# A change to a kernel

A Trainium2 kernel in Tile. Each change is traced through the code before it is run; then its result is given, and at the end why.

## The inputs

From the reference program:

~~~python
D_MODEL = 1024
BATCH = 1
SEQ = 512
DEPTH = 2
N_MIXERS = 2
N_HGRN_LAYERS = (DEPTH + 1) // 2
N_DSA_LAYERS = DEPTH // 2
HGRN_EXPAND = 128
HGRN_HEADS = D_MODEL // HGRN_EXPAND
HGRN_DK = HGRN_EXPAND
HGRN_DV = D_MODEL // HGRN_HEADS
HGRN_CHUNK = 32
ATT_HEADS = 16
ATT_HEAD_DIM = D_MODEL // ATT_HEADS
ATT_KV_HEADS = 2
ATT_GROUP = ATT_HEADS // ATT_KV_HEADS
IDX_HEADS = 8
IDX_HEAD_DIM = 64
TOPK_MAX = 256
Q_BLOCK = 128
DSA_SPLITS = (ATT_HEADS * ATT_HEAD_DIM, ATT_KV_HEADS * ATT_HEAD_DIM, ATT_KV_HEADS * ATT_HEAD_DIM,
              IDX_HEADS * IDX_HEAD_DIM, IDX_HEAD_DIM, IDX_HEADS)
DSA_IN_WIDTH = sum(DSA_SPLITS)
REL_BUCKETS = 32
REL_MAX_DIST = 128
D_FF = 2816
CONV_WIDTH = 3
EPS = 1e-6
NEG_BIG = -1e30
TINY = 1e-30
kernel_name = "hybrid_hgrn2_dsa_convffn_trunk"
_drawn_inputs = setup_inputs
def setup_inputs(seed: int = 0) -> dict:
    key = jax.random.key(seed)
    ks = jax.random.split(key, 16)
    D = D_MODEL
    def dense(k, shape, fan_in):
        return jax.random.normal(k, shape, jnp.float32) * fan_in ** -0.5
    return {
        "x": jax.random.normal(ks[0], (BATCH, SEQ, D), jnp.float32),
        "attn_norm": 1.0 + 0.05 * jax.random.normal(ks[1], (DEPTH, D), jnp.float32),
        "ffn_norm": 1.0 + 0.05 * jax.random.normal(ks[2], (DEPTH, D), jnp.float32),
        "hgrn_w_in": dense(ks[3], (N_HGRN_LAYERS, D, 4 * D), D),
        "hgrn_w_out": dense(ks[4], (N_HGRN_LAYERS, D, D), D),
        "hgrn_gate_norm": 1.0 + 0.05 * jax.random.normal(ks[5], (N_HGRN_LAYERS, HGRN_DV), jnp.float32),
        "hgrn_lower_bounds": 0.1 * jax.random.normal(ks[6], (N_HGRN_LAYERS, D), jnp.float32),
        "dsa_w_in": dense(ks[7], (N_DSA_LAYERS, D, DSA_IN_WIDTH), D),
        "dsa_w_out": dense(ks[8], (N_DSA_LAYERS, D, D), D),
        "rel_bias": 0.1 * jax.random.normal(ks[9], (REL_BUCKETS, ATT_HEADS), jnp.float32),
        "ffn_w_up": dense(ks[10], (DEPTH, D, 2 * D_FF), D),
        "ffn_conv_w": dense(ks[11], (DEPTH, CONV_WIDTH, 2 * D_FF), CONV_WIDTH),
        "ffn_conv_b": 0.01 * jax.random.normal(ks[12], (DEPTH, 2 * D_FF), jnp.float32),
        "ffn_w_down": dense(ks[13], (DEPTH, D_FF, D), D_FF),
        "final_norm": 1.0 + 0.05 * jax.random.normal(ks[14], (D,), jnp.float32),
    }
def setup_inputs(seed=0):
    import zlib
    import numpy as np
    out = dict(_drawn_inputs(seed))
    spreads = {}
    factors = {'rel_bias': 5.201, 'ffn_conv_b': 4.448}
    for name, (base, spread) in spreads.items():
        noise = np.random.default_rng([zlib.crc32(name.encode()), seed]).standard_normal(out[name].shape)
        drawn = base * np.exp(spread * noise) if base else spread * noise
        out[name] = __import__('jax').numpy.asarray(drawn.astype(out[name].dtype))
    for name, factor in factors.items():
        out[name] = (out[name] * factor).astype(out[name].dtype)
    return out
~~~

## The kernel

This version passes the check below. Parts that the changes do not touch are left out, as marked.

~~~python
from contextlib import ExitStack
import concourse.bass as bass
import concourse.tile as tile
from concourse import mybir
from concourse._compat import with_exitstack
from concourse.masks import make_identity
F32 = mybir.dt.float32
F32R = mybir.dt.float32r
BF16 = mybir.dt.bfloat16
U8 = mybir.dt.uint8
AF = mybir.ActivationFunctionType
ALU = mybir.AluOpType
PSUM = bass.MemoryType.PSUM
DRAM = bass.MemoryType.DRAM
P = 128
D = 1024
T = 512
KB = D // P
TT = T // P
EPS = 1e-6
NEG = -1e30
TINY = 1e-30
DFF = 2816
FB = DFF // P
NH = 8
AH = 16
BAND = 384
LEVELS = (4, 8, 16)
REL_BUCKETS = 32
REL_MAX = 128
START, RATE, LEV = 3.8, 0.55, 1.25
@with_exitstack
def trunk(ctx: ExitStack, tc: tile.TileContext, xT, vecs, convs, hgrn_w_in, hgrn_w_out, dsa_w_in, dsa_w_out,
          rel_bias, ffn_w_up, ffn_w_down, c_masks, c_onehot, out, dbg=None, stop=99):
    nc = tc.nc
    dbg = dbg or {}
    ctx.enter_context(tc.manual_schedule(engines={mybir.EngineType.PE}))
    const = ctx.enter_context(tc.tile_pool(name="const", bufs=1))
    wraw = ctx.enter_context(tc.tile_pool(name="wraw", bufs=3))
    wsp = ctx.enter_context(tc.tile_pool(name="wsp", bufs=3))
    ps = ctx.enter_context(tc.tile_pool(name="ps", bufs=8, space=PSUM))
    dram = ctx.enter_context(tc.tile_pool(name="dram", bufs=1, space=DRAM))
    def bank(name):
        return ps.tile([P, 512], F32, name=name, tag="bank")
    def show(key, ap):
        if key in dbg:
            nc.sync.dma_start(dbg[key], ap)
    xp = ctx.enter_context(tc.tile_pool(name="xp", bufs=1))
    hT = xp.tile([P, KB, T], F32, name="hT")
    xh = xp.tile([P, KB, T], F32R, name="xh")
    xl = xp.tile([P, KB, T], F32R, name="xl")
    nrm = ctx.enter_context(tc.tile_pool(name="nrm", bufs=2))
    cols = const.tile([P, 49], F32, name="cols")
    nc.scalar.dma_start(cols, vecs)
    gn_col = cols[:, 48:49]
    ident = const.tile([P, P], F32, name="ident")
    make_identity(nc, ident)
    convc = const.tile([P, 2, 4, 2 * FB], F32, name="convc")
    ones = const.tile([P, 2], F32, name="ones")
    nc.vector.memset(ones, 1.0)
    warm = const.tile([P, 2], F32, name="warm")
    nc.scalar.activation(warm, ones, AF.Exp)
    half = const.tile([P, 4], F32, name="half")
    nc.gpsimd.memset(half, -0.5)
    ones_r = const.tile([P, P], F32R, name="ones_r")
    nc.vector.memset(ones_r.bitcast(F32), 1.0)
    wb = bank("wb")
    for _ in range(8):
        nc.tensor.matmul(wb, ones_r, ones_r[:, None, :].to_broadcast([P, 4, P]), start=True, stop=True)
    rstd_c = const.tile([P, TT], F32, name="rstd_c")
    rstd_r = const.tile([P, T], F32, name="rstd_r")
    far = const.tile([P, AH], F32, name="far")
    sqa = const.tile([P, T], F32, name="sqa")
    Z = dram.tile([AH, P, BAND], F32, name="Z")
    def gain(base, k):
        return cols[:, base + k:base + k + 1]
    def late_constants():
        yield 6.0
        raw = wraw.tile([P, 1024], F32, name="wr", tag="wr")
# ... lines 80 to 82 left out
        for i in range(3):
            nc.vector.tensor_copy(pairs[:, i], mk[:, None, i * 64:i * 64 + 64].to_broadcast([P, TT, 64]))
        nc.scalar.dma_start(convc.rearrange("p l w b -> p (l w b)"), convs)
        nc.scalar.dma_start(far, bass.AP(tensor=rel_bias.tensor, offset=rel_bias.offset + (REL_BUCKETS - 1) * AH,
                                         ap=[[0, P], [1, AH]]))
        rb, oneh = raw[:REL_BUCKETS, 1000:1000 + AH], raw[:REL_BUCKETS, 576:576 + BAND]
        nc.scalar.dma_start(rb, rel_bias)
        nc.scalar.dma_start(oneh, c_onehot)
        yield 6.0
        pz = bank("pz")
        nc.tensor.matmul(pz[:AH, :BAND], rb, oneh, start=True, stop=True)
        bz = mk[:AH, :BAND]
        nc.vector.tensor_copy(bz[:, :256], pz[:AH, :256])
        nc.vector.memset(bz[:, 256:], NEG)
        nc.scalar.dma_start(Z, bz[:, None, :].to_broadcast([AH, P, BAND]))
    def split_gain(base, k):
        nc.scalar.activation(xh[:, k, :], hT[:, k, :], AF.Copy, scale=gain(base, k))
        nc.vector.scalar_tensor_tensor(xl[:, k, :], hT[:, k, :], gain(base, k), xh[:, k, :].bitcast(F32),
                                       op0=ALU.mult, op1=ALU.subtract)
    lo_engine = [nc.vector]
    def split(dst_h, dst_l, src, lo=nc.vector, hi=None):
        if hi:
            hi.tensor_copy(dst_h, src)
        else:
            nc.scalar.activation(dst_h, src, AF.Copy)
        lo.tensor_tensor(dst_l, src, dst_h.bitcast(F32), op=ALU.subtract)
    def wunit(src, nk, n, first=False, dst=None):
        raw = wraw.tile([P, 1024], F32, name="wr", tag="wr")
        rv = raw[:, :nk * n].rearrange("p (k n) -> p k n", k=nk)
        nc.sync.dma_start(rv, src.rearrange("(k p) n -> p k n", p=P))
        if dst:
            hi, lo = (a.rearrange("p a b -> p (a b)") for a in dst)
        else:
            hi = wsp.tile([P, 1024], F32R, name="whi", tag="whi")
            lo = wsp.tile([P, 1024], F32R, name="wlo", tag="wlo")
        split(hi[:, :nk * n], lo[:, :nk * n], raw[:, :nk * n], lo_engine[0], nc.vector if first else None)
        return (hi[:, :nk * n].rearrange("p (k n) -> p k n", k=nk),
                lo[:, :nk * n].rearrange("p (k n) -> p k n", k=nk))
    def mm3(o, ah, al, bh, bl, start, stop):
        nc.tensor.matmul(o, ah, bh, start=start, stop=False)
        nc.tensor.matmul(o, ah, bl, start=False, stop=False)
        nc.tensor.matmul(o, al, bh, start=False, stop=stop)
    def proj_T(w, c0, n=P, hook=None):
        wh, wl = wunit(w[:, c0:c0 + n], KB, n)
        o = bank("pj")
        for k in range(KB):
            mm3(o[:n], wh[:, k, :], wl[:, k, :], xh[:, k, :], xl[:, k, :], k == 0, k == KB - 1)
            yield 0.65
            if hook and k in hook:
                hook[k]()
        return o
    side, done = [], set()
    def add_side(gen, rate=1.0):
        side.append([gen, rate, 0.0])
    def step(e):
        c = next(e[0], None)
        if c is None:
            side.remove(e)
        else:
            e[2] -= c
    def weave(gen):
        for c in gen:
            for e in list(side):
                e[2] += c * e[1]
                while e in side and e[2] > 0:
                    step(e)
    def drain(until=lambda: False):
        while side and not until():
            step(side[0])
            side.append(side.pop(0)) if side else None
    def square(n, pool=None):
        if n == 0:
            nc.scalar.activation(sqa, hT[:, n, :], AF.Square)
        else:
            sq = pool.tile([P, T], F32, name="sq", tag="tmp", bufs=3) if pool else nrm.tile([P, T], F32, name="sq", bufs=1)
            nc.scalar.activation(sq, hT[:, n, :], AF.Square)
            (nc.gpsimd if pool else nc.vector).tensor_tensor(sqa, sqa, sq, op=ALU.add)
    def after_block(base, n):
        if base is not None:
            split_gain(base, n)
        square(n)
        if base is None:
            add_side(turn_out(n))
    def turn_out(n):
        nc.scalar.activation(hT[:, n, :], hT[:, n, :], AF.Copy, scale=gain(40, n))
        yield 4.0 + 1.2 * (n % 4)
        pt = bank("pt")
        for t in range(TT):
            nc.tensor.transpose(pt[:, t * P:(t + 1) * P], hT[:, n, t * P:(t + 1) * P], ident)
        nc.scalar.activation(hT[:, n, :], pt, AF.Copy)
        yield 0.5
    def norm_chain(wait=3.6):
# ... lines 175 to 178 left out
        dg = nrm.tile([P, T], F32, name="sq", bufs=1).rearrange("p (a b) -> p a b", b=P)
        ms = nrm.tile([P, TT], F32, name="ms")
# ... lines 181 to 192 left out
    def rows():
        assert f"rows{len(norms)}" in done
        return rstd_r
    def out_proj(w, nk, bh, bl, base, need=None, pre=(), groups=((0, 4), (4, 2), (6, 1), (7, 1))):
        pre = list(pre)
        for n0, nn in groups:
            acc = [bank("px") for _ in range(nn)]
            step_k = 8 // nn
            for k0 in range(0, nk, step_k):
                kn = min(step_k, nk - k0)
                wh, wl = pre.pop(0) if pre else wunit(w[k0 * P:(k0 + kn) * P, n0 * P:(n0 + nn) * P], kn, nn * P)
                for kk in range(kn):
                    k = k0 + kk
                    if need:
                        need(k)
                    for n in range(nn):
                        mm3(acc[n], wh[:, kk, n * P:(n + 1) * P], wl[:, kk, n * P:(n + 1) * P],
                            bh[:, k, :], bl[:, k, :], k == 0, k == nk - 1)
                        yield 0.65
            for n in range(nn):
                nc.vector.tensor_tensor(hT[:, n0 + n, :], acc[n], hT[:, n0 + n, :], op=ALU.add)
                after_block(base, n0 + n)
    def last_blocks(w, nk, bh, bl):
        parts = []
        for hf in range(2):
# ... lines 218 to 234 left out
    def leave(hf, n, acc, cs):
        h, s2 = hT[:, 6 + n, cs], nrm.tile([P, T], F32, name="sq", bufs=1)[:, :256]
# ... lines 237 to 244 left out
        pt, pq = leaving[hf], leaving["pq", hf]
# ... lines 246 to 254 left out
        ms = nrm.tile([P, TT], F32, name="ms")
# ... lines 256 to 265 left out
    def ffn(l, next_base):
        with tc.tile_pool(name=f"ff{l}", bufs=1) as fp, tc.tile_pool(name=f"fw{l}", bufs=2) as fw:
            ah = fp.tile([P, FB, T], F32R, name="ah")
            al = fp.tile([P, FB, T], F32R, name="al")
            ub = [fp.tile([P, T + 2], F32, name=f"ub{i}") for i in range(4)]
            for u in ub:
                nc.gpsimd.memset(u[:, 0:2], 0.0)
            def conv(o, b, i):
                u = ub[i]
                nc.vector.tensor_tensor(u[:, 2:], o, rows(), op=ALU.mult)
                c = fw.tile([P, T], F32, name="c", bufs=4)
                cc = [convc[:, l, w, b:b + 1] for w in range(4)]
                nc.scalar.activation(c, u[:, 2:], AF.Identity, scale=cc[2], bias=cc[3])
                nc.vector.scalar_tensor_tensor(c, u[:, 1:T + 1], cc[1], c, op0=ALU.mult, op1=ALU.add)
                nc.vector.scalar_tensor_tensor(c, u[:, 0:T], cc[0], c, op0=ALU.mult, op1=ALU.add)
                return c
            def finish(j, pg, pu):
                g = conv(pg, j, (2 * j) % 4)
                nc.scalar.activation(g, g, AF.Silu)
                u = conv(pu, FB + j, (2 * j + 1) % 4)
                nc.vector.tensor_tensor(g, g, u, op=ALU.mult)
                split(ah[:, j, :], al[:, j, :], g)
            def up():
                pend = None
                for j in range(FB):
                    pg = yield from proj_T(ffn_w_up[l], j * P)
                    if pend:
                        finish(*pend)
                    pu = yield from proj_T(ffn_w_up[l], DFF + j * P)
                    pend = (j, pg, pu)
                yield 0
                finish(*pend)
# ... lines 298 to 307 left out
    hg = sh.enter_context(tc.tile_pool(name="hg", bufs=1))
    hw = sh.enter_context(tc.tile_pool(name="hw", bufs=2))
    masks = hg.tile([P, len(LEVELS), P], U8, name="masks")
    pairs = hg.tile([P, 3, TT, 64], U8, name="pairs")
    vN = hg.tile([P, TT, D], F32, name="vN")
    oh = hg.tile([P, NH, T], F32R, name="oh")
    ol = hg.tile([P, NH, T], F32R, name="ol")
    lb_e = hg.tile([P, NH], F32, name="lb_e")
    lb = hg.tile([P, NH], F32, name="lb")
    omlb = hg.tile([P, NH], F32, name="omlb")
    lbr = hg.tile([P, NH], F32, name="lbr")
    bl = cols[:, 32:40]
    def lower_bound():
        nc.vector.tensor_tensor(lb_e, bl, bl, op=ALU.subtract)
        nc.scalar.activation(lb_e, lb_e, AF.Exp)
        nc.vector.reciprocal(lbr, lb_e)
        nc.vector.tensor_tensor(lb_e, lb_e, lbr, op=ALU.mult)
        nc.vector.tensor_tensor(lb, lb_e, lb_e, op=ALU.subtract)
        nc.vector.tensor_scalar(omlb, lb, -1.0, 1.0, op0=ALU.mult, op1=ALU.add)
# ... lines 327 to 362 left out
    def values_out():
        for t in range(TT):
            nc.scalar.activation(vN[:, t, :512], vacc[t], AF.Copy, scale=rstd_c[:, t:t + 1])
    heads = {}
    def fq(h):
        hs = slice(h, h + 1)
        pf = yield from proj_T(w_in, D + h * P)
        f = hw.tile([P, T], F32, name="f", bufs=3)
        k = hw.tile([P, T], F32, name="k", bufs=3)
        def forget():
            fr = hw.tile([P, T], F32, name="fr", tag="tmp", bufs=3)
            nc.vector.tensor_tensor(fr, pf, rows(), op=ALU.mult)
            nc.scalar.activation(f, fr, AF.Sigmoid)
            nc.scalar.activation(k, fr, AF.Sigmoid, scale=-1.0)
            nc.vector.tensor_scalar(f, f, omlb[:, hs], lb[:, hs], op0=ALU.mult, op1=ALU.add)
            nc.vector.tensor_scalar(f, f, TINY, None, op0=ALU.max)
            nc.vector.tensor_scalar(k, k, omlb[:, hs], None, op0=ALU.mult)
            if h == 0:
                values_out()
        pq = yield from proj_T(w_in, h * P, hook={3: forget})
        q = hw.tile([P, T], F32, name="q", bufs=3)
        nc.vector.tensor_tensor(q, pq, rows(), op=ALU.mult)
        heads[h] = [q, f, k]
    def gate(h):
        pg = yield from proj_T(w_in, 3 * D + h * P)
        g = hw.tile([P, T], F32, name="g")
        nc.vector.tensor_tensor(g, pg, rows(), op=ALU.mult)
        gs = hw.tile([P, T], F32, name="gs", tag="tmp", bufs=3)
        nc.scalar.activation(gs, g, AF.Sigmoid)
        nc.gpsimd.tensor_tensor(g, g, gs, op=ALU.mult)
        heads[h].append(g)
    def recur(h):
        q, f, k = heads[h]
        Sd = hw.tile([P, TT, P], F32, name="Sd")
        S1 = hw.tile([P, 2, P], F32, name="S1")
        S2 = hw.tile([P, 2, 256], F32, name="S2")
        qf = hw.tile([P, T], F32, name="qf")
        nc.vector.tensor_tensor(qf, q, f, op=ALU.mult)
        w = [hw.tile([P, T], F32, name=f"w{i}", tag="tmp", bufs=3) for i in range(3)]
        q2, k2, f2 = (a.rearrange("p (n two) -> p n two", two=2) for a in (qf, k, f))
        q4, k4 = (a.rearrange("p (n four) -> p n four", four=4) for a in (qf, k))
        ftree = hw.tile([P, T], F32, name="ftree")
# ... lines 405 to 429 left out
        wp = []
        for i, n in enumerate((512, 512, 256)):
            wh = hw.tile([P, n], F32R, name=f"wh{i}", bufs=1)
            wl = hw.tile([P, n], F32R, name=f"wl{i}", bufs=1)
# ... lines 434 to 452 left out
        while m < T:
# ... lines 454 to 474 left out
            if m in (16, 32):
                kc = hw.tile([P, 256], F32, name="kc")
# ... lines 477 to 505 left out
        sq = hw.tile([P, P], F32, name="sqo")
        so = hw.tile([P, TT], F32, name="so")
# ... lines 508 to 510 left out
        ro = hw.tile([P, TT], F32, name="ro")
        nc.gpsimd.tensor_tensor(ro, so, half, op=ALU.pow)
        y = hw.tile([P, TT, P], F32, name="y")
# ... lines 514 to 518 left out
        pt = bank("pt")
# ... lines 520 to 523 left out
        nc.vector.scalar_tensor_tensor(g, pt, gn_col, g, op0=ALU.mult, op1=ALU.mult)
# ... lines 525 to 539 left out
    def need(k):
        drain(lambda: k in done)
    weave(out_proj(hgrn_w_out[0], KB, oh, ol, 16, need))
    assert not side
    show("oh", oh.bitcast(F32))
    sh.close()
    show("h1", hT)
    if stop <= 1:
        return
    ffn(0, 8)
    show("h2", hT)
    if stop <= 2:
        return
    w_in = dsa_w_in[0]
    O_K, O_V, O_QI = D, D + P, D + 2 * P
    O_KI = O_QI + 512
    with ExitStack() as sx:
        ds_ = sx.enter_context(tc.tile_pool(name="ds", bufs=1))
        bias = ds_.tile([P, AH, T], F32, name="bias")
        qh = ds_.tile([P, KB, T], F32R, name="qh")
        ql = ds_.tile([P, KB, T], F32R, name="ql")
        kh = [ds_.tile([P, T], F32R, name=f"kh{i}") for i in range(2)]
        kl = [ds_.tile([P, T], F32R, name=f"kl{i}") for i in range(2)]
        rows2 = (slice(0, 64), slice(64, 128))
        def stack(b, src, lo):
            a, c = qh[:, b, :], ql[:, b, :]
            top_, bot = rows2
            nc.scalar.activation(a[top_], src[top_], AF.Copy)
            nc.scalar.activation(c[bot], src[bot], AF.Copy)
            lo.tensor_tensor(a[bot], src[top_], a[top_].bitcast(F32), op=ALU.subtract)
            lo.tensor_tensor(c[top_], src[bot], c[bot].bitcast(F32), op=ALU.subtract)
        vh = ds_.tile([P, 3, 2, 192], F32R, name="vh")
        vl = ds_.tile([P, 3, 2, 192], F32R, name="vl")
        vf = ds_.tile([P, 3, 2, 192], F32, name="vf")
        sel = [None] + [ds_.tile([P, (t + 1) * P], BF16, name=f"sel{t}") for t in range(1, TT)]
        identb = ds_.tile([P, P], BF16, name="identb")
        wN = ds_.tile([P, TT, 8], F32, name="wN")
        scs = ds_.tile([P, 9 * P], F32, name="scs")
        sc = [None, scs[:, 7 * P:], scs[:, 4 * P:7 * P], scs[:, :4 * P]]
        m8 = ds_.tile([P, TT, 8], F32, name="m8")
        with ExitStack() as sy:
            iy = sx.enter_context(tc.tile_pool(name="iy", bufs=1))
            ix = sy.enter_context(tc.tile_pool(name="ix", bufs=1))
            ki_h = ix.tile([P, T], F32R, name="ki_h")
            ki_l = ix.tile([P, T], F32R, name="ki_l")
            def scaled(o, n=P, c=1.0):
                tmp = iy.tile([P, T], F32, name="tmp")
                if n < P:
                    nc.vector.tensor_tensor(tmp[:n], o[:n], rows()[:n], op=ALU.mult)
                    return tmp
                nc.scalar.activation(tmp[:n], o[:n], AF.Copy, scale=c)
                nc.gpsimd.tensor_tensor(tmp[:n], tmp[:n], rows()[:n], op=ALU.mult)
                return tmp
            kw = []
            def kw_evac(o):
                tmp = scaled(o, 72)
                for r in (slice(0, 64), slice(64, 128)):
                    nc.scalar.activation(ki_h[r], tmp[:64], AF.Copy)
                nc.vector.tensor_tensor(ki_l[:64], tmp[:64], ki_h[:64].bitcast(F32), op=ALU.subtract)
                nc.vector.tensor_tensor(ki_l[64:], tmp[:64], ki_h[:64].bitcast(F32), op=ALU.subtract)
                kw.append(tmp)
            def kw_weights():
                tmp = kw.pop()
                pw = bank("pw")
                for t in range(TT):
                    nc.tensor.transpose(pw[:, t * 72:(t + 1) * 72], tmp[:72, t * P:(t + 1) * P], ident[:72, :72])
                for t in range(TT):
                    nc.vector.tensor_scalar(wN[:, t, :], pw[:, t * 72 + 64:(t + 1) * 72], 8 ** -0.5 * 64 ** -0.5,
                                            rstd_c[:, t:t + 1], op0=ALU.mult, op1=ALU.mult)
            def setup():
                yield 7.0
                nc.sync.dma_start(bias[:, :, 256:],
                                  bass.AP(tensor=Z.tensor, offset=Z.offset + 127,
                                          ap=[[BAND - 1, P], [P * BAND, AH], [1, 256]]))
                nc.vector.tensor_copy(identb, ident)
                for a in (vh.bitcast(F32), vl.bitcast(F32), vf):
                    nc.gpsimd.memset(a, 0.0)
                for h in range(0, AH, 4):
                    nc.scalar.activation(bias[:, h:h + 4, :256], far[:, h:h + 4, None].to_broadcast([P, 4, 256]), AF.Copy)
                    yield 3.0
            def head_in():
                pk = yield from proj_T(w_in, O_KI, 72)
                for b in range(4):
                    o = yield from proj_T(w_in, O_QI + b * P,
                                          hook=({7: lambda: kw_evac(pk)}, {2: kw_weights}, None, None)[b])
                    lo_engine[0] = nc.gpsimd
                    stack(4 + b, o, nc.vector)
            def dots():
                for t in range(1, TT):
                    w = (t + 1) * P
                    ts_ = slice(t * P, (t + 1) * P)
                    for b in range(4):
                        o = [bank("pi") for _ in range(2)]
                        for r in (slice(0, P), None):
                            for e in range(2):
                                r_ = r or rows2[e]
                                nc.tensor.matmul(o[e][:, :w], (qh, ql)[e][r_, 4 + b, ts_], (ki_h if r else ki_l)[r_, :w],
                                                 start=bool(r), stop=not r)
                        yield 0.22 * (t + 1)
                        for e in range(2):
                            i = 2 * b + e
                            if i == 0:
                                nc.vector.tensor_scalar(sc[t], o[e][:, :w], 0.0, wN[:, t, 0:1],
                                                        op0=ALU.max, op1=ALU.mult)
                            else:
                                r_ = ix.tile([P, T], F32, name="relu", bufs=2)
                                nc.scalar.activation(r_[:, :w], o[e][:, :w], AF.Relu)
                                nc.vector.scalar_tensor_tensor(sc[t], r_[:, :w], wN[:, t, i:i + 1], sc[t],
                                                               op0=ALU.mult, op1=ALU.add)
                    nc.gpsimd.affine_select(sc[t][:, w - P:], sc[t][:, w - P:], pattern=[[-1, P]], base=0,
                                            channel_multiplier=1, compare_op=ALU.is_ge, fill=NEG)
                    done.add(f"sc{t}")
                    if t == 1:
                        add_side(top((1,)), 0.4)
            def top(ts):
                while any(f"sc{t}" not in done for t in ts):
                    yield 0.5
                for r in range(16):
                    for t in ts:
                        nc.vector.max(m8[:, t, :], sc[t])
                    for t in ts:
                        nc.vector.match_replace(sc[t], m8[:, t, :], sc[t], -3e38)
                    yield sum(2 * (0.065 + (t + 1) * P / 960) for t in ts)
                for t in ts:
                    nc.vector.tensor_scalar(sel[t], sc[t], -2e38, NEG, op0=ALU.is_gt, op1=ALU.mult)
                    done.add(f"sel{t}")
                if 3 not in ts:
                    add_side(top((2, 3)), 0.55)
            def k_out(pk):
                tmp = scaled(pk)
                for g in range(2):
                    r, r_ = rows2[g], rows2[1 - g]
                    split(kh[g][r], kl[g][r], tmp[r], nc.gpsimd)
                    nc.scalar.activation(kh[g][r_], kh[g][r].bitcast(F32), AF.Copy)
                    nc.scalar.activation(kl[g][r_], kl[g][r].bitcast(F32), AF.Copy)
            def v_out():
                tmp = kw.pop()
                pt = bank("pt")
                for s in range(TT):
                    nc.tensor.transpose(pt[:, s * P:(s + 1) * P], tmp[:, s * P:(s + 1) * P], ident)
                ptv = pt.rearrange("p (s g c) -> p s g c", s=TT, g=2)
                split(vh[:, :, :, 64:128], vl[:, :, :, 64:128], ptv[:, :3])
                nc.scalar.activation(vf[:, :2, :, 64:128], ptv[:, :2], AF.Copy)
                nc.scalar.activation(vf[:, 2, :, 64:128], ptv[:, 3], AF.Copy)
            def rest_in():
                pk = yield from proj_T(w_in, O_K)
                pv = yield from proj_T(w_in, O_V, hook={3: lambda: k_out(pk)})
                for b in range(KB):
                    lo_engine[0] = nc.vector if b >= 6 else nc.gpsimd
                    o = yield from proj_T(w_in, b * P, hook={3: lambda: kw.append(scaled(pv)), 7: v_out}
                                          if b == 0 else None)
                    tmp = scaled(o, P, 0.125)
                    stack(b, tmp, nc.gpsimd)
                    done.add(f"q{b}")
                done.add("q8")
            add_side(norm_chain())
            add_side(setup())
# ... lines 697 to 699 left out
            for c in rest:
                weave([c])
                if "q1" in done and "sc3" in done:
                    break
        at = sx.enter_context(tc.tile_pool(name="at", bufs=2))
        pth = xh.rearrange("p k t -> p (k t)")
        ptl = xl.rearrange("p k t -> p (k t)")
        p3s = at.tile([P, 1280], F32, name="p3s", bufs=1)
        probs = {}
        def masked(b, e):
            return scs[:, e * T:e * T + T]
        def mask3(b):
            if b < KB and f"m{b}" not in done:
                done.add(f"m{b}")
                for e in range(2):
                    nc.gpsimd.tensor_tensor(masked(b, e), bias[:, 2 * b + e, :], sel[3], op=ALU.add)
        def scores(u):
            hf, b = u
            g = b // 4
            tiles = (2 * hf, 2 * hf + 1)
            if hf == 0:
                pb = [bank("pl") for _ in range(2)]
                ps_ = {(t, e): pb[e][:, t * 256:t * 256 + 256] for t in tiles for e in range(2)}
            else:
                ps_ = {}
            mx = [at.tile([P, 2], F32, name="mx", bufs=6) for e in range(2)]
            L = [[None, None], [None, None]]
            def products(t):
                w = (t + 1) * P
                wp = max(w, 256)
                ts_ = slice(t * P, t * P + P)
                if hf:
                    for e in range(2):
                        ps_[t, e] = bank("pl")
                if t == 3:
                    mask3(b)
                elif t:
                    for e in range(2):
                        nc.tensor.matmul(ps_[t, e][:, :w], identb, sel[t], start=True, stop=False)
                for k_, r in ((kh, None), (kl, rows2)):
                    for e in range(2):
                        r_ = r[e] if r else slice(0, P)
                        nc.tensor.matmul(ps_[t, e][:, :wp], (qh, ql)[e][r_, b, ts_], k_[g][r_, :wp],
                                         start=t in (0, 3) and k_ is kh, stop=k_ is kl)
            def biased(j, t):
                w = (t + 1) * P
                for e in range(2):
                    L[e][j] = at.tile([P, 384 + j * P], F32, name=f"L{j}", bufs=4)
                    nc.vector.tensor_tensor_reduce(L[e][j][:, :w], ps_[t, e][:, :w],
                                                   masked(b, e) if t == 3 else bias[:, 2 * b + e, (3 - t) * P:],
                                                   scale=1.0,
                                                   scalar=-3e38, op0=ALU.add, op1=ALU.max,
                                                   accum_out=mx[e][:, j:j + 1])
            for j, t in enumerate(tiles):
                products(t)
                if hf:
                    biased(j, t)
                yield 1.2 * max(t, 1) / 3
            if hf == 0:
                for j, t in enumerate(tiles):
                    biased(j, t)
            for e in range(2):
                nm = at.tile([P, 2], F32, name="nm", bufs=4)
                sm = at.tile([P, 2], F32, name="sm", bufs=4)
                rs = at.tile([P, 2], F32, name="rs", bufs=4)
                nc.vector.tensor_scalar(nm, mx[e], -1.0, None, op0=ALU.mult)
                for j, t in enumerate(tiles):
                    l = L[e][j][:, :(t + 1) * P]
                    nc.scalar.activation(l, l, AF.Exp, bias=nm[:, j:j + 1], accum_out=sm[:, j:j + 1])
                nc.vector.reciprocal(rs, sm)
                for j, t in enumerate(tiles):
                    l = L[e][j][:, :(t + 1) * P]
                    if t == 3:
                        nc.gpsimd.tensor_tensor(l, l, rs[:, j:j + 1].to_broadcast([P, T]), op=ALU.mult)
                    else:
                        nc.vector.tensor_scalar(l, l, rs[:, j:j + 1], None, op0=ALU.mult)
            probs[u] = L
            if {"sel3", "q8"} <= done:
                later = [c for f, c in units[units.index(u) + 1:] if f]
                mask3(later[0] if later else KB)
        def mixv(u):
            hf, b = u
            kv = b // 4
            L = probs.pop(u)
            ns = 2 * hf + 1
            pf = []
            slots = []
            for e in range(2):
                slot = slots_used[0] % 4 * 768
                slots_used[0] += 1
                slots.append(slot)
                if hf:
                    p3 = p3s[:, 768 + slot // 6:768 + slot // 6 + P]
                else:
                    p3 = p3s[:, e * 384:e * 384 + 384]
                for s0 in range(0, ns + 1, 2):
                    pt = bank("pt")
                    for s in (s0, s0 + 1):
                        for j in range(2):
                            if s < ns or j == 1:
                                c = (s - s0) * 256 + (j * P if s < ns else 0)
                                nc.tensor.transpose(pt[:, c:c + P], L[e][j][:, s * P:(s + 1) * P], ident)
                    n = 256 * min(2, ns - s0)
                    c = slice(slot + s0 * 256, slot + s0 * 256 + n)
                    if hf == 0:
                        nc.scalar.activation(p3, pt[:, :384], AF.Copy)
                    else:
                        split(pth[:, c], ptl[:, c], pt[:, :n])
                        if s0 + 1 == ns:
                            nc.scalar.activation(p3, pt[:, 256:384], AF.Copy)
                    yield 0.4
                pf.append(p3)
            yield None
            o = bank("pav")
            for e in range(2):
                c = slice(64, 192) if e == 0 else slice(0, 128)
                if hf == 0:
                    nc.tensor.matmul(o[:, :256], vf[:, 0, kv, c], pf[e][:, :256], start=e == 0, stop=False)
                    yield 0.43
                else:
                    for s in range(ns):
                        sl = slice(slots[e] + s * 256, slots[e] + s * 256 + 256)
                        mm3(o[:, :256], vh[:, s, kv, c], vl[:, s, kv, c], pth[:, sl], ptl[:, sl],
                            e == 0 and s == 0, False)
                        yield 0.33
                nc.tensor.matmul(o[:, P:256], vf[:, 1 + hf, kv, c], pf[e][:, -P:], start=False, stop=e == 1)
                yield 0.22
            c = slice(hf * 256, hf * 256 + 256)
            split(qh[:, b, c], ql[:, b, c], o[:, :256])
        slots_used = [0]
        units = [(0, b) for b in range(6)]
        for b in range(KB):
            units += [(1, b)] + ([(0, 6 + b)] if b < 2 else [])
        DEPTH = 2
        def attend():
            late = ()
            for i in range(-DEPTH, len(units) + 1):
                if i == 0:
                    yield 5.0
                m = mixv(units[i]) if 0 <= i < len(units) else iter(())
                for c in m:
                    if c is None:
                        break
                    yield c
                if i == len(units) - 1:
                    prefetch()
                if i + DEPTH < len(units):
                    hf, b = units[i + DEPTH]
                    while ("sel3" if hf else "sel1") not in done or f"q{KB if hf else min(b + 2, KB)}" not in done:
                        yield 0.3
                    yield from scores((hf, b))
                yield from late
                late = ()
                if i >= 0 and i < len(units):
                    if units[i][0]:
                        late = m
# ... lines 856 to 858 left out
        def prefetch():
            pre.append(wunit(dsa_w_out[0][:2 * P, :4 * P], 2, 4 * P))
            pre.append(wunit(dsa_w_out[0][2 * P:4 * P, :4 * P], 2, 4 * P))
        att = attend()
        add_side(att, 1.5)
        weave(rest)
        lo_engine[0] = nc.vector
        side[:] = [e for e in side if e[0] is not att]
        weave(att)
        assert not side
        show("oT", qh.bitcast(F32))
        weave(out_proj(dsa_w_out[0], KB, qh, ql, 24, pre=pre))
    show("h3", hT)
    if stop <= 3:
        return
    ffn(1, None)
    drain()
def laid_out(i):
    import numpy as np
    rows = [i["attn_norm"].reshape(-1, P), i["ffn_norm"].reshape(-1, P), i["hgrn_lower_bounds"].reshape(-1, P),
            i["final_norm"].reshape(-1, P), i["hgrn_gate_norm"].reshape(-1, P)]
    conv = np.concatenate([i["ffn_conv_w"], i["ffn_conv_b"][:, None]], 1).reshape(-1, P)
    a = {"xT": i["x"][0].T.reshape(KB, P, T).transpose(1, 0, 2), "vecs": np.concatenate(rows).T, "convs": conv.T}
    for n in ("hgrn_w_in", "hgrn_w_out", "dsa_w_in", "dsa_w_out", "rel_bias", "ffn_w_up", "ffn_w_down"):
        a[n] = i[n]
    return {n: np.ascontiguousarray(v) for n, v in a.items()}
def constants():
    import math
    import numpy as np
    i = np.arange(P)
    masks = np.zeros((P, len(LEVELS), P), np.float32)
    for l, m in enumerate(LEVELS):
        s, t = i[:, None] // m, i[None, :] // m
        masks[:, l, :] = (s % 2 == 0) & (t == s + 1)
# ... lines 893 to 901 left out
    onehot = (bucket[None, :] == np.arange(REL_BUCKETS)[:, None]).astype(np.float32)
    return {"c_masks": masks, "c_onehot": onehot}
def kernel(**inputs):
    import numpy as np
# ... lines 906 to 909 left out
    for name, a in {**laid_out({n: np.asarray(v) for n, v in inputs.items()}), **constants()}.items():
        arrays[f"in_{name}_dram"] = a
        args.append(nc.dram_tensor(f"in_{name}_dram", a.shape, mybir.dt.from_np(a.dtype), kind="ExternalInput").ap())
    args.append(nc.dram_tensor("out_0_dram", (1, T, D), F32, kind="ExternalOutput").ap())
# ... lines 914 to 918 left out
~~~

## The check

Each version is built for the chip and then run in the instruction-level simulator with its race detector on. The run must end, and the outputs must be finite and agree with the reference within bounds. A version can fail by a data race, a semaphore race, a deadlock, NaN or inf, wrong values, a read of memory that it has not written, or a refusal by the build. The simulator fills memory that was never written with NaN and refuses most reads of bytes that still belong to an earlier tile. Tile gives a tile its slot at its first write; tiles of one tag take their slots in the order in which the code first writes them, while other ready work may be reordered; a deadlock over slots is found when the kernel is built.

## Change 1, to the kernel above

~~~diff
--- before.py
+++ after.py
@@ -29,6 +29,13 @@
 REL_BUCKETS = 32
 REL_MAX = 128
 START, RATE, LEV = 3.8, 0.55, 1.25
+class Halves:
+    def __getitem__(self, at):
+        p, k, c = at
+        n = KB // 2
+        if isinstance(k, slice):
+            return self.tiles[k.start // n][p, k.start % n:k.start % n + k.stop - k.start, c]
+        return self.tiles[k // n][p, k % n, c]
 @with_exitstack
 def trunk(ctx: ExitStack, tc: tile.TileContext, xT, vecs, convs, hgrn_w_in, hgrn_w_out, dsa_w_in, dsa_w_out,
           rel_bias, ffn_w_up, ffn_w_down, c_masks, c_onehot, out, dbg=None, stop=99):
@@ -47,8 +54,12 @@
             nc.sync.dma_start(dbg[key], ap)
     xp = ctx.enter_context(tc.tile_pool(name="xp", bufs=1))
     hT = xp.tile([P, KB, T], F32, name="hT")
-    xh = xp.tile([P, KB, T], F32R, name="xh")
-    xl = xp.tile([P, KB, T], F32R, name="xl")
+    xs = ctx.enter_context(tc.tile_pool(name="xs", bufs=4))
+    xh, xl = Halves(), Halves()
+    def new_x():
+        for x in (xh, xl):
+            x.tiles = [xs.tile([P, KB // 2, T], F32R, name="x", tag="x") for _ in range(2)]
+    new_x()
     nrm = ctx.enter_context(tc.tile_pool(name="nrm", bufs=2))
     cols = const.tile([P, 49], F32, name="cols")
     nc.scalar.dma_start(cols, vecs)
@@ -92,8 +103,8 @@
         pz = bank("pz")
         nc.tensor.matmul(pz[:AH, :BAND], rb, oneh, start=True, stop=True)
         bz = mk[:AH, :BAND]
-        nc.vector.tensor_copy(bz[:, :256], pz[:AH, :256])
-        nc.vector.memset(bz[:, 256:], NEG)
+        nc.vector.tensor_scalar(bz[:, :256], pz[:AH, :256], -1.0, None, op0=ALU.mult)
+        nc.vector.memset(bz[:, 256:], -NEG)
         nc.scalar.dma_start(Z, bz[:, None, :].to_broadcast([AH, P, BAND]))
     def split_gain(base, k):
         nc.scalar.activation(xh[:, k, :], hT[:, k, :], AF.Copy, scale=gain(base, k))
@@ -568,9 +579,7 @@
             nc.scalar.activation(c[bot], src[bot], AF.Copy)
             lo.tensor_tensor(a[bot], src[top_], a[top_].bitcast(F32), op=ALU.subtract)
             lo.tensor_tensor(c[top_], src[bot], c[bot].bitcast(F32), op=ALU.subtract)
-        vh = ds_.tile([P, 3, 2, 192], F32R, name="vh")
-        vl = ds_.tile([P, 3, 2, 192], F32R, name="vl")
-        vf = ds_.tile([P, 3, 2, 192], F32, name="vf")
+        vf = ds_.tile([P, TT, 2, 192], F32, name="vf")
         sel = [None] + [ds_.tile([P, (t + 1) * P], BF16, name=f"sel{t}") for t in range(1, TT)]
         identb = ds_.tile([P, P], BF16, name="identb")
         wN = ds_.tile([P, TT, 8], F32, name="wN")
@@ -612,10 +621,10 @@
                                   bass.AP(tensor=Z.tensor, offset=Z.offset + 127,
                                           ap=[[BAND - 1, P], [P * BAND, AH], [1, 256]]))
                 nc.vector.tensor_copy(identb, ident)
-                for a in (vh.bitcast(F32), vl.bitcast(F32), vf):
-                    nc.gpsimd.memset(a, 0.0)
+                nc.gpsimd.memset(vf, 0.0)
                 for h in range(0, AH, 4):
-                    nc.scalar.activation(bias[:, h:h + 4, :256], far[:, h:h + 4, None].to_broadcast([P, 4, 256]), AF.Copy)
+                    nc.scalar.activation(bias[:, h:h + 4, :256], far[:, h:h + 4, None].to_broadcast([P, 4, 256]),
+                                         AF.Copy, scale=-1.0)
                     yield 3.0
             def head_in():
                 pk = yield from proj_T(w_in, O_KI, 72)
@@ -630,11 +639,10 @@
                     ts_ = slice(t * P, (t + 1) * P)
                     for b in range(4):
                         o = [bank("pi") for _ in range(2)]
-                        for r in (slice(0, P), None):
+                        for k_ in (ki_h, ki_l):
                             for e in range(2):
-                                r_ = r or rows2[e]
-                                nc.tensor.matmul(o[e][:, :w], (qh, ql)[e][r_, 4 + b, ts_], (ki_h if r else ki_l)[r_, :w],
-                                                 start=bool(r), stop=not r)
+                                nc.tensor.matmul(o[e][:, :w], (qh, ql)[e][:, 4 + b, ts_], k_[:, :w],
+                                                 start=k_ is ki_h, stop=k_ is ki_l)
                         yield 0.22 * (t + 1)
                         for e in range(2):
                             i = 2 * b + e
@@ -661,7 +669,7 @@
                         nc.vector.match_replace(sc[t], m8[:, t, :], sc[t], -3e38)
                     yield sum(2 * (0.065 + (t + 1) * P / 960) for t in ts)
                 for t in ts:
-                    nc.vector.tensor_scalar(sel[t], sc[t], -2e38, NEG, op0=ALU.is_gt, op1=ALU.mult)
+                    nc.vector.tensor_scalar(sel[t], sc[t], -2e38, -NEG, op0=ALU.is_gt, op1=ALU.mult)
                     done.add(f"sel{t}")
                 if 3 not in ts:
                     add_side(top((2, 3)), 0.55)
@@ -677,10 +685,7 @@
                 pt = bank("pt")
                 for s in range(TT):
                     nc.tensor.transpose(pt[:, s * P:(s + 1) * P], tmp[:, s * P:(s + 1) * P], ident)
-                ptv = pt.rearrange("p (s g c) -> p s g c", s=TT, g=2)
-                split(vh[:, :, :, 64:128], vl[:, :, :, 64:128], ptv[:, :3])
-                nc.scalar.activation(vf[:, :2, :, 64:128], ptv[:, :2], AF.Copy)
-                nc.scalar.activation(vf[:, 2, :, 64:128], ptv[:, 3], AF.Copy)
+                nc.scalar.activation(vf[:, :, :, 64:128], pt.rearrange("p (s g c) -> p s g c", s=TT, g=2), AF.Copy)
             def rest_in():
                 pk = yield from proj_T(w_in, O_K)
                 pv = yield from proj_T(w_in, O_V, hook={3: lambda: k_out(pk)})
@@ -688,7 +693,7 @@
                     lo_engine[0] = nc.vector if b >= 6 else nc.gpsimd
                     o = yield from proj_T(w_in, b * P, hook={3: lambda: kw.append(scaled(pv)), 7: v_out}
                                           if b == 0 else None)
-                    tmp = scaled(o, P, 0.125)
+                    tmp = scaled(o, P, -0.125)
                     stack(b, tmp, nc.gpsimd)
                     done.add(f"q{b}")
                 done.add("q8")
@@ -702,9 +707,6 @@
                 if "q1" in done and "sc3" in done:
                     break
         at = sx.enter_context(tc.tile_pool(name="at", bufs=2))
-        pth = xh.rearrange("p k t -> p (k t)")
-        ptl = xl.rearrange("p k t -> p (k t)")
-        p3s = at.tile([P, 1280], F32, name="p3s", bufs=1)
         probs = {}
         def masked(b, e):
             return scs[:, e * T:e * T + T]
@@ -722,7 +724,7 @@
                 ps_ = {(t, e): pb[e][:, t * 256:t * 256 + 256] for t in tiles for e in range(2)}
             else:
                 ps_ = {}
-            mx = [at.tile([P, 2], F32, name="mx", bufs=6) for e in range(2)]
+            mn = [at.tile([P, 2], F32, name="mn", bufs=6) for e in range(2)]
             L = [[None, None], [None, None]]
             def products(t):
                 w = (t + 1) * P
@@ -736,10 +738,9 @@
                 elif t:
                     for e in range(2):
                         nc.tensor.matmul(ps_[t, e][:, :w], identb, sel[t], start=True, stop=False)
-                for k_, r in ((kh, None), (kl, rows2)):
+                for k_ in (kh, kl):
                     for e in range(2):
-                        r_ = r[e] if r else slice(0, P)
-                        nc.tensor.matmul(ps_[t, e][:, :wp], (qh, ql)[e][r_, b, ts_], k_[g][r_, :wp],
+                        nc.tensor.matmul(ps_[t, e][:, :wp], (qh, ql)[e][:, b, ts_], k_[g][:, :wp],
                                          start=t in (0, 3) and k_ is kh, stop=k_ is kl)
             def biased(j, t):
                 w = (t + 1) * P
@@ -748,50 +749,35 @@
                     nc.vector.tensor_tensor_reduce(L[e][j][:, :w], ps_[t, e][:, :w],
                                                    masked(b, e) if t == 3 else bias[:, 2 * b + e, (3 - t) * P:],
                                                    scale=1.0,
-                                                   scalar=-3e38, op0=ALU.add, op1=ALU.max,
-                                                   accum_out=mx[e][:, j:j + 1])
+                                                   scalar=3e38, op0=ALU.add, op1=ALU.min,
+                                                   accum_out=mn[e][:, j:j + 1])
             for j, t in enumerate(tiles):
                 products(t)
                 if hf:
                     biased(j, t)
-                yield 1.2 * max(t, 1) / 3
+                yield (0.47, 0.66, 0.87, 0.92)[t]
             if hf == 0:
                 for j, t in enumerate(tiles):
                     biased(j, t)
+            sm = at.tile([P, 2, 2], F32, name="sm", bufs=4)
+            rs = at.tile([P, 2, 2, 64], F32, name="rs", bufs=4)
             for e in range(2):
-                nm = at.tile([P, 2], F32, name="nm", bufs=4)
-                sm = at.tile([P, 2], F32, name="sm", bufs=4)
-                rs = at.tile([P, 2], F32, name="rs", bufs=4)
-                nc.vector.tensor_scalar(nm, mx[e], -1.0, None, op0=ALU.mult)
                 for j, t in enumerate(tiles):
                     l = L[e][j][:, :(t + 1) * P]
-                    nc.scalar.activation(l, l, AF.Exp, bias=nm[:, j:j + 1], accum_out=sm[:, j:j + 1])
-                nc.vector.reciprocal(rs, sm)
-                for j, t in enumerate(tiles):
-                    l = L[e][j][:, :(t + 1) * P]
-                    if t == 3:
-                        nc.gpsimd.tensor_tensor(l, l, rs[:, j:j + 1].to_broadcast([P, T]), op=ALU.mult)
-                    else:
-                        nc.vector.tensor_scalar(l, l, rs[:, j:j + 1], None, op0=ALU.mult)
-            probs[u] = L
+                    nc.scalar.activation(l, l, AF.Exp, bias=mn[e][:, j:j + 1], scale=-1.0, accum_out=sm[:, j, e:e + 1])
+            nc.vector.reciprocal(rs, sm[:, :, :, None].to_broadcast([P, 2, 2, 64]))
+            probs[u] = L, rs
             if {"sel3", "q8"} <= done:
                 later = [c for f, c in units[units.index(u) + 1:] if f]
                 mask3(later[0] if later else KB)
         def mixv(u):
             hf, b = u
             kv = b // 4
-            L = probs.pop(u)
+            L, rs = probs.pop(u)
             ns = 2 * hf + 1
-            pf = []
-            slots = []
+            n = (ns + 1) * 256
+            px = xs.tile([P, 2, n], F32, name=f"px{hf}", tag="x")
             for e in range(2):
-                slot = slots_used[0] % 4 * 768
-                slots_used[0] += 1
-                slots.append(slot)
-                if hf:
-                    p3 = p3s[:, 768 + slot // 6:768 + slot // 6 + P]
-                else:
-                    p3 = p3s[:, e * 384:e * 384 + 384]
                 for s0 in range(0, ns + 1, 2):
                     pt = bank("pt")
                     for s in (s0, s0 + 1):
@@ -799,34 +785,24 @@
                             if s < ns or j == 1:
                                 c = (s - s0) * 256 + (j * P if s < ns else 0)
                                 nc.tensor.transpose(pt[:, c:c + P], L[e][j][:, s * P:(s + 1) * P], ident)
-                    n = 256 * min(2, ns - s0)
-                    c = slice(slot + s0 * 256, slot + s0 * 256 + n)
-                    if hf == 0:
-                        nc.scalar.activation(p3, pt[:, :384], AF.Copy)
-                    else:
-                        split(pth[:, c], ptl[:, c], pt[:, :n])
-                        if s0 + 1 == ns:
-                            nc.scalar.activation(p3, pt[:, 256:384], AF.Copy)
-                    yield 0.4
-                pf.append(p3)
+                    if s0 + 1 == ns:
+                        nc.tensor.transpose(pt[:, 384:], rs[:, e].rearrange("p a b -> p (a b)"), ident)
+                    nc.scalar.activation(px[:, e, s0 * 256:s0 * 256 + 512], pt, AF.Copy)
+                    yield 0.45
             yield None
             o = bank("pav")
             for e in range(2):
                 c = slice(64, 192) if e == 0 else slice(0, 128)
-                if hf == 0:
-                    nc.tensor.matmul(o[:, :256], vf[:, 0, kv, c], pf[e][:, :256], start=e == 0, stop=False)
+                for s in range(ns):
+                    nc.tensor.matmul(o[:, :256], vf[:, s, kv, c], px[:, e, s * 256:s * 256 + 256],
+                                     start=e == 0 and s == 0, stop=False)
                     yield 0.43
-                else:
-                    for s in range(ns):
-                        sl = slice(slots[e] + s * 256, slots[e] + s * 256 + 256)
-                        mm3(o[:, :256], vh[:, s, kv, c], vl[:, s, kv, c], pth[:, sl], ptl[:, sl],
-                            e == 0 and s == 0, False)
-                        yield 0.33
-                nc.tensor.matmul(o[:, P:256], vf[:, 1 + hf, kv, c], pf[e][:, -P:], start=False, stop=e == 1)
+                nc.tensor.matmul(o[:, P:256], vf[:, ns, kv, c], px[:, e, n - 256:n - P], start=False, stop=e == 1)
                 yield 0.22
             c = slice(hf * 256, hf * 256 + 256)
-            split(qh[:, b, c], ql[:, b, c], o[:, :256])
-        slots_used = [0]
+            on = at.tile([P, 2, P], F32, name="on", bufs=2)
+            nc.vector.tensor_tensor(on, o[:, :256].rearrange("p (a b) -> p a b", b=P), px[:, :, n - P:], op=ALU.mult)
+            split(qh[:, b, c], ql[:, b, c], on.rearrange("p a b -> p (a b)"))
         units = [(0, b) for b in range(6)]
         for b in range(KB):
             units += [(1, b)] + ([(0, 6 + b)] if b < 2 else [])
@@ -867,6 +843,7 @@
         weave(att)
         assert not side
         show("oT", qh.bitcast(F32))
+        new_x()
         weave(out_proj(dsa_w_out[0], KB, qh, ql, 24, pre=pre))
     show("h3", hT)
     if stop <= 3:
~~~

### Trace

1. The hunks in order.
- `Halves` and `new_x`: `xh` and `xl` become two [P, 4, 512] F32R tiles each, 8 KiB per partition, pool `xs`, tag "x", bufs=4.
- `late_constants`: the table in `Z` is negated and its masked part becomes `-NEG`.
- `vh`, `vl` go; `vf` becomes [P, 4, 2, 192]; one memset remains.
- `setup`: the far bias is copied with scale -1.
- `dots`: the low product takes all 128 rows of `ki_l`.
- `top`: `sel` carries +1e30.
- `v_out`: a single copy into `vf`. `rest_in`: q scaled by -0.125.
- `pth`, `ptl`, `p3s` go.
- `scores`: min for max, full-row `kl`, `sm` [P,2,2], `rs` [P,2,2,64], no scaling of L.
- `mixv`: `px` from `xs`, tag "x", with `rs` transposed into its last columns; fp32 products; the result multiplied into `on`.
- `new_x()` before the `out_proj` of `dsa_w_out`.

2. Does the sign flip agree throughout? q, the near table, the far bias and the mask all change sign, so the stored value is minus the logit and a masked entry is about +1e30. `op1=ALU.min` with start 3e38 gives minus the maximum logit, and `AF.Exp` with `scale=-1.0` and that bias gives exp(logit - max). A doubly masked 2e30 is finite in fp32. The signs agree.

3. Are the full-row low products legal in value? In `qh[:, b]` rows 0-63 hold the high part of head 0 and rows 64-127 its low part; `ql` is the mirror for head 1. `ki_l` is written on `[:64]` and `[64:]`; `kl[g]` on `r` and `r_`. All 128 rows are written, and the extra term is low times low, a small correct contribution.

4. Is the normaliser indexed correctly? `sm[:, j, e:e + 1]` makes the axes tile j, head e. `rs[:, e]` in `mixv` therefore selects tile index e for both heads, shape [P, 2, 64] flattened to [P, 128]. Its transpose puts head 0 on partitions 0-63 and head 1 on 64-127, for tile e's queries. The slices `slice(64, 192)` and `slice(0, 128)` of `vf` put the heads' outputs on those same partitions, and `o` columns a*128+b are tile a. `px[:, :, n - P:]` is [P, 2, 128], matching `on`. The index named e there is really j, and it fits.

5. Does `pt` have an unwritten column when copied whole? For hf=0, s0=0: s=0 fills 0-255, s=1 equals ns and fills 256-383, and `rs` fills 384-511. For hf=1, s0=0 fills 512 columns, and s0=2 fills 0-255, 256-383 and 384-511. `px` takes 512 columns each time, n = 512 or 1024. The final product reads `n - 256:n - P`, tile s=ns with j=1. `vf[:, ns]` is slot 1 or 3, both written by `v_out`. Complete.

6. New operands: `on` reads one PSUM input, `o`, and one SBUF input, which the Trainium skill's PSUM page permits on VectorE. The remaining GpSimd work takes SBUF only. The pools lose `vh`, `vl` (9 KiB) and `p3s` (5 KiB) and gain about 1.5 KiB for `vf` plus 6 KiB for `rs` and `on`; space shrinks.

7. When does `px` get a slot? Four slots of tag "x" exist, and the first four tiles are `xh.tiles[0..1]` and `xl.tiles[0..1]`. The first `px` is the fifth tile of the tag. Its first write is
`nc.scalar.activation(px[:, e, s0 * 256:s0 * 256 + 512], pt, AF.Copy)`.
A slot frees only after the last access to one of the four. Who accesses them last? `proj_T` in `rest_in` reads `xh[:, k, :], xl[:, k, :]` for k = 0..7, both halves of both, for every b up to 7. So all four are held until the b=7 projection's matmuls.

8. Can a hf=0 unit reach `mixv` before b=7's projection? The units begin `(0, b) for b in range(6)`. `scores` of a hf=0 unit waits for "sel1" and `q{min(b + 2, KB)}`: q2 for (0,0), q3 for (0,1), q4 for (0,2). With DEPTH 2, i=-2 and i=-1 emit scores for b=0 and 1; i=0 yields 5.0, then runs `mixv((0,0))` as far as `yield None`, then scores of (0,2) after q4, then the rest of m through the partly unseen tail. None of these waits for q7 or q8. `add_side(att, 1.5)` followed by `weave(rest)` deliberately interleaves the two on the PE.

9. Is sel1 early enough? `top((1,))` costs 16 × 2 × (0.065 + 256/960) = 10.6, at rate 0.4 about 26 units of woven cost after sc1. `rest_in` costs 5.2 per projection: ten projections, 52 units in all, with q4 near 36 and q7 at 52. Where `dots` is started stands in the omitted lines 697 to 699. With sc1 near the start of the rest, sel1 comes near 30; scores, the 5.0 and the transposes take about 8 units at rate 1.5, some 5.5 of rest. The first pav product then comes near 38, with b=6 and 7 still to be issued. An earlier sc1 moves this no sooner than q4, near 36. The removed code points the same way: hf=0 had its own part of `p3s`, and only hf=1, gated on q8, used `pth` over `xh`.

10. What happens on the PE? `tc.manual_schedule(engines={mybir.EngineType.PE})` keeps PE instructions as written. The order is: transposes of (0,0) into `pt`; scores of (0,2); `nc.tensor.matmul(o[:, :256], vf[:, s, kv, c], px[...])`; later the projections b=6 and 7. The pav product waits for the ScalarE copy into `px`. That copy waits for a slot of tag "x". The slot waits for the b=7 projection, which stands behind the pav product on the PE. The Trainium skill's TensorE page states that matmuls start and complete in program order, with only weight loads pulled ahead, and `manual_schedule` keeps PE in written order when the build schedules, so the later projection cannot pass. This is a closed cycle over slots, which the build finds.

11. Does another slot or a smaller tile break the cycle? The hf=0 `px` is 4 KiB, but a tag's slots are sized to the largest tile and counted as four; no fifth exists. All four x tiles are read by every projection, so no one of them frees early. The cycle stands whenever a hf=0 pav product precedes the last projection.

12. Would the late `new_x()` add a fault? Its tiles are first written by `split_gain` in the `out_proj` of `dsa_w_out`, after all `px` uses are issued; it adds none.

13. Weighing: the arithmetic, indexing and writers in steps 2 to 6 hold. The fault is the sharing of tag "x" between live projection inputs and hf=0 units meant to run among those projections. It depends on sel1 being done before the rest is spent, which the printed rates and waits make likely. The forecast is a deadlock over slots at the build; the remaining doubt is the start of `dots` in the omitted lines.

Verdict before the run: it deadlocks (chance of passing: 10 in 100).

### Result

The version deadlocked.

~~~text
DeadlockException: Deadlock detected!
Tile px0_5902 (needed by I-5908, InstActivation from kernel.py::790) is waiting for a slot of tag 'x' of pool 'xs' (bufs=4); all of that tag's slots are held by x_78, x_79, x_80, x_81.
Tile whi_6978 (needed by I-6980, InstActivation from kernel.py::118) is waiting for a slot of tag 'whi' (without tag= or offset=, a tile's tag is its name) of pool 'wsp' (bufs=3); all of that tag's slots are held by whi_5931, whi_6024, whi_6117.
Tile wr_7100 (needed by I-7101, InstDMACopy from kernel.py::123) is waiting for a slot of tag 'wr' (without tag= or offset=, a tile's tag is its name) of pool 'wraw' (bufs=3); all of that tag's slots are held by wr_6976, wr_6982, wr_7070.
If the tiles on a line above must be live at the same time, raise bufs= for their tag or give some of them another tag.
  line 891, in kernel: with tile.TileContext(nc) as tc:
~~~

## Trying a fix

Step 10 of the trace found this fault. The first line of the message confirms it: px0_5902, written at kernel.py::790, lacks a slot of 'x' because x_78 to x_81 hold all four. The whi_6978 and wr_7100 lines are projection weights queued behind that cycle.

~~~diff
--- before.py
+++ after.py
@@ -777,5 +777,8 @@
             ns = 2 * hf + 1
             n = (ns + 1) * 256
-            px = xs.tile([P, 2, n], F32, name=f"px{hf}", tag="x")
+            if hf:
+                px = xs.tile([P, 2, n], F32, name="px1", tag="x")
+            else:
+                px = at.tile([P, 2, n], F32, name="px0", bufs=1)
             for e in range(2):
                 for s0 in range(0, ns + 1, 2):
~~~

The hf=0 tile no longer waits for projection inputs, and px1 comes only after the q8 gate, when every projection is issued. One px0 buffer should do, since p3s was single for hf=0 before. It costs 4 KiB; the pools had lost 14 KiB and gained about 7.5 KiB. The remaining risk is a second fault behind the deadlock, in the late new_x() or the left-out tail of attend, which looks small. Chance of passing: 85 in 100.

The patched version passed the check.

The run confirms that `px0` in pool `at` breaks the cycle and that `bufs=1` suffices there; nothing was run on a chip. The patch cures the fault for the check. It gives up 4 KiB and the sharing of tag "x" by the hf=0 tiles, and the first copy of each later hf=0 unit waits for the last use of the previous `px0`.

## Why change 1 failed

A tile with no free slot in its tag waits for the last use of a tile that holds one. If for every such tile that use stands on PE behind an instruction that needs the new tile, the wait has no end, because `manual_schedule` keeps PE in written order. The rule comes from the message's slot count and the code's PE order. Before the change, `p3s` protected the hf=0 units, and only q8-gated units wrote over `xh` and `xl`.

On a chip. The build stops while the instructions are being ordered, so no program exists and nothing reaches a chip.

The trace in hindsight. Steps 7 to 10 decided it, and they hold. Step 12's finding about the late `new_x()` holds as well: the patched version keeps that line and passed. Step 9 estimated the timing with the start of `dots` left out; the message settles that doubt. Step 11 rightly says that the 4 KiB size of the hf=0 tile gives it no slot of its own within the tag; the patched version gives it one outside the tag.

To carry over. When a change gives a new tile the tag of live tiles and that tag has no spare slot, check that at least one of the old tiles can be released without an instruction that needs the new tile. On an engine kept in written order, here PE, the last use of that old tile must not be written behind such an instruction.
